# A change to a kernel

A Trainium2 kernel in raw Bass. Each change is traced through the code before it is run; then its result is given, and at the end why.

## The inputs

From the reference program:

~~~python
D_MODEL = 1024
BATCH = 1
SEQ = 256
DEPTH = 1
DEC_BATCH = 8
DEC_SEQ = 1
PAST_LEN = 1024
PAGE_SIZE = 128
GDN_HEADS = 8
GDN_DK = 64
GDN_DV = 64
GDN_CONV = 4
GDN_CHUNK = 64
GDN_QKV = 2 * GDN_HEADS * GDN_DK + GDN_HEADS * GDN_DV
DSA_HEADS = 8
DSA_KV_HEADS = 4
DSA_DH = 64
IDX_HEADS = 4
IDX_DIM = 64
TOPK_MAX = 256
Q_BLOCK = 128
MEM_LEN = 256
MEM_HEADS = 4
MEM_DH = 128
N_BRANCH = 3
BRANCH_W = 512
N_EXPERTS = 32
TOP_K = 4
D_FF = 1024
SWIGLU_LIMIT = 7.0
SWIGLU_ALPHA = 1.702
MOE_BLOCK = 128
EPS = 1e-6
SPLITS = (GDN_QKV, GDN_HEADS * GDN_DV, GDN_HEADS, GDN_HEADS,
          DSA_HEADS * DSA_DH, DSA_KV_HEADS * DSA_DH, DSA_KV_HEADS * DSA_DH,
          IDX_HEADS * IDX_DIM, IDX_DIM, IDX_HEADS,
          MEM_HEADS * MEM_DH, N_BRANCH * D_MODEL)
D_IN = sum(SPLITS)
kernel_name = "hybrid_gdn_dsa_mem_moe_step"
F32 = jnp.float32
gather_rows = jax.vmap(_rows)
~~~

The reference program's inputs, by name, type and shape:

~~~text
x_prompt: float32 [1, 256, 1024]
x_sample: float32 [8, 1, 1024]
cache_k: float32 [1, 80, 128, 4, 64]
cache_v: float32 [1, 80, 128, 4, 64]
cache_k_idx: float32 [1, 80, 128, 64]
cache_mem_k: float32 [1, 8, 256, 4, 128]
cache_mem_v: float32 [1, 8, 256, 4, 128]
state_gdn: float32 [1, 8, 8, 64, 64]
state_conv: float32 [1, 8, 3, 1536]
page_table: int32 [8, 8]
mem_prompt: float32 [1, 256, 1024]
norm_attn: float32 [1, 1024]
w_in: float32 [1, 1024, 6996]
conv_w: float32 [1, 4, 1536]
gdn_a_log: float32 [1, 8]
gdn_dt_bias: float32 [1, 8]
gdn_norm: float32 [1, 64]
norm_mem: float32 [1, 1024]
w_mem_kv: float32 [1, 1024, 1024]
w_branch: float32 [1, 3, 512, 1024]
w_out: float32 [1, 1024, 1024]
norm_ffn: float32 [1, 1024]
w_router: float32 [1, 1024, 32]
b_router: float32 [1, 32]
w_gate_up: float32 [1, 32, 1024, 2048]
b_gate_up: float32 [1, 32, 2048]
w_down: float32 [1, 32, 1024, 1024]
b_down: float32 [1, 32, 1024]
norm_final: float32 [1024]
~~~

## The kernel

This version passes the check below. Parts that the changes do not touch are left out, as marked.

~~~python
from contextlib import ExitStack
import concourse.bass as bass
from concourse import mybir
F32 = mybir.dt.float32
I32 = mybir.dt.int32
ALU = mybir.AluOpType
ACT = mybir.ActivationFunctionType
AX = mybir.AxisListType.X
P = 128
D = 1024
KD = D // P
NP, NS = 256, 8
NT = NP + NS
TOK = [(0, P), (P, P), (NP, NS)]
PAST, PAGE, NPAGES, NPOOL = 1024, 128, 8, 80
L = PAST + 1
NEG = -1e30
TAKEN = -3e38
# ... lines 19 to 26 stand in the diff
C_QKV, C_Z, C_B, C_A, C_DQ, C_DK, C_IQ, C_IK, C_IW, C_MQ, C_G = (
    0, 1536, 2048, 2056, 2064, 2576, 3088, 3344, 3408, 3412, 3924)
# ... lines 29 to 34 left out
RING_END = CHUNKS * 2048
PT0 = RING_END
HT0 = PT0 + NTILES * NT
# ... lines 38 to 43 stand in the diff
        ("sv_ps", 1), ("xT_ps", 8), ("memT_ps", 8), ("sidx_scores", 1), ("iw_ps", 1), ("sc8_ps", 1),
        ("iscore_ps", 2), ("mkT_ps", 4), ("tok_ps", 3), ("PTm_ps", 1), ("smv_step", 8),
        ("s64_ps", 1), ("PT64_ps", 1), ("sv_step", 8), ("cstate_ps", 1), ("crow_ps", 1),
# ... lines 47 to 53 stand in the diff
        ("smk_ready", 16), ("sm_exp", 1), ("sk_ready", 32), ("sa_exp", 1), ("csig_ready", 12),
        ("softplus_ready", 1), ("qksq_ready", 8), ("qkroot_ready", 8), ("eG_ready", 1),
        ("EG_ready", 4), ("gam_ready", 2), ("osq_ready", 4), ("oroot_ready", 4), ("root2_ready", 3),
        ("h2T_ready", 8), ("pexp_ready", 3), ("root3_ready", 3),
# ... lines 58 to 77 left out
def program(nc, x_prompt, x_sample, cache_k, cache_v, cache_k_idx, cache_mem_k, cache_mem_v,
# ... lines 79 to 84 left out
    with ctx:
        A = ctx.enter_context(nc.sbuf_tensor("arena", [P, ARENA], F32))
        def sb(name, cols, dt=F32):
            return ctx.enter_context(nc.sbuf_tensor(name, [P, cols], dt))
        sems = {}
        def S(name):
            if name in SHARED:
                name = SHARED[name][0]
            if name not in sems:
                sems[name] = ctx.enter_context(nc.semaphore(name))
            return sems[name]
        def after(name, count):
            return S(name), SHARED[name][1] + count
        def area(at, *shape):
            n = 1
            for s in shape:
                n *= s
            v = A[:, at:at + n]
            if len(shape) == 2:
                v = v.rearrange("p (a b) -> p a b", a=shape[0])
            if len(shape) == 3:
                v = v.rearrange("p (a b c) -> p a b c", a=shape[0], b=shape[1])
            return v
        bank = [ctx.enter_context(nc.psum_tensor(f"bank{i}", [P, 512], F32)) for i in range(8)]
        ident = sb("ident", P)
        blockones = sb("blockones", P)
        ones = sb("ones", P)
        before = sb("before", P)
# ... lines 113 to 115 left out
        strict = sb("strict", 64)
        level = sb("level", 6 * 64)
        headsel = sb("headsel", 512)
        seq64 = sb("seq64", 64)
# ... lines 120 to 126 stand in the diff
        svec = area(KT0, P)
        svT = sb("svT", 64)
        gnorm = sb("gnorm", 1)
        alog = sb("alog", 2)
# ... lines 131 to 185 left out
        X = area(Z0 + 7168, 2, 512)
# ... lines 187 to 206 left out
        acc = area(Z0 + 2112, 3, 1024)
        sgate = area(Z0 + 5184, 2, NT)
        gmul = area(Z0 + 5712, 2, NT)
# ... lines 210 to 237 stand in the diff
        npass = sb("npass", 4, I32)
        cntf = sb("cntf", 8)
        ring = area(0, CHUNKS, 2048)
        block = ctx.enter_context(nc.Block())
        def w_cols(w, c0, n):
            return w.rearrange("(k p) n -> p k n", p=P)[:, :, c0:c0 + n]
        pieces = [("idx", w_cols(w_in[0], C_IQ, 324), 324), ("dkv", w_cols(w_in[0], C_DK, 512), 512),
                  ("dq", w_cols(w_in[0], C_DQ, 512), 512), ("mq", w_cols(w_in[0], C_MQ, 512), 512),
                  ("mkw", w_cols(w_mem_kv[0], 0, 512), 512), ("mvw", w_cols(w_mem_kv[0], 512, 512), 512),
# ... lines 247 to 254 stand in the diff
            i = index[name]
            w = pieces[i][2]
# ... lines 257 to 259 left out
        def wait_piece(eng, name):
            i = index[name]
            eng.wait_ge(S(f"slot{i % RING_SLOTS}_loaded"), 16 * (i // RING_SLOTS + 1))
# ... lines 263 to 274 left out
        def wait_unit(eng, n):
            per = 16 * NPAGES
            got = sum(32 if units[m][0][0] == "m" else per for m in range(n % 3, n + 1, 3))
            eng.wait_ge(S(f"kv{n % 3}_loaded"), got)
# ... lines 279 to 298 left out
        def _(sp):
            sp.dma_start(xraw[:, 0:2, :], x_prompt[0].rearrange("(a p) d -> p a d", p=P)).then_inc(S("x_loaded"), 16)
            sp.dma_start(xraw[0:NS, 2, :], x_sample.rearrange("b o d -> (b o) d")).then_inc(S("x_loaded"), 16)
            sp.dma_start(memraw, mem_prompt[0].rearrange("(a p) d -> p a d", p=P)).then_inc(S("x_loaded"), 16)
            for i, (name, src, w) in enumerate(pieces):
                if i >= RING_SLOTS:
                    old = pieces[i - RING_SLOTS][0]
                    if old in n_proj:
                        sp.wait_ge(S("proj_done"), n_proj[old])
                    else:
                        sp.wait_ge(S("br_ps"), 8 * int(old[-2 if old[0] == "g" else -1]) + (4 if old[0] == "g" and old[-1] == "0" else 8))
                done = S(f"slot{i % RING_SLOTS}_loaded")
                if name[0:2] == "br":
                    src = w_branch[0, int(name[2])]
                    if name != "br1":
                        sp.dma_start(piece_view(name), src.rearrange("(c p) n -> p c n", p=P)).then_inc(done, 16)
                    else:
                        rows = src.rearrange("(t u j d) n -> u d t j n", t=2, u=2, j=2)
                        for u in range(2):
                            for t in range(2):
                                ins = sp.dma_start(piece_view(name)[u * 64:u * 64 + 64, 2 * t:2 * t + 2, :], rows[u][:, t])
# ... lines 320 to 343 stand in the diff
            sp.wait_ge(S("out_written"), 32)
        @block.gpsimd
        def _(pool):
            n = [0]
            def link(ins):
                n[0] += 1
                ins.then_inc(S("pool_done"), 1)
                pool.wait_ge(S("pool_done"), n[0])
# ... lines 352 to 367 left out
            pool.sem_inc(S("ident_ready"), 1)
# ... lines 369 to 405 left out
            pool.sem_inc(S("consts_ready"), 1)
# ... lines 407 to 434 left out
            pool.wait_ge(*after("sv_step", NS))
# ... lines 436 to 453 left out
            pool.dma_start(acc[:, 0:2, :], x_prompt[0].rearrange("(a p) d -> p a d", p=P)).then_inc(S("xagain_loaded"), 16)
            pool.dma_start(acc[0:NS, 2, :], x_sample.rearrange("b o d -> (b o) d")).then_inc(S("xagain_loaded"), 16)
            pool.dma_start(gffn, norm_ffn[0].partition_broadcast(P)).then_inc(S("moe_small"), 16)
# ... lines 457 to 464 stand in the diff
        def _(act):
            n = [0]
            def link(ins):
                n[0] += 1
                ins.then_inc(S("act_done"), 1)
                act.wait_ge(S("act_done"), n[0])
            def signal(ins, name):
                ins.then_inc(S(name), 1)
# ... lines 473 to 479 left out
            act.sem_inc(S("root_ready"), 1)
# ... lines 481 to 516 left out
            for dst_p, dst_s, t in ((k_prompt, k_sample, ktok), (v_prompt, v_sample, vtok)):
                act.dma_start(dst_p[0, 0].rearrange("(a p) h d -> p a (h d)", p=P), t[:, 0:2, :]).then_inc(S("act_stored"), 16)
                act.dma_start(dst_s[0].rearrange("b o h d -> (b o) (h d)"), t[0:NS, 2, :]).then_inc(S("act_stored"), 16)
            act.dma_start(kidx_prompt[0, 0].rearrange("(a p) d -> p a d", p=P), iktok[:, 0:2, :]).then_inc(S("act_stored"), 16)
            act.dma_start(kidx_sample[0].rearrange("b o d -> (b o) d"), iktok[0:NS, 2, :]).then_inc(S("act_stored"), 16)
# ... lines 522 to 590 left out
            for j, (c0, w) in enumerate(TOK):
                act.wait_ge(*after("x1_ready", 2 * (j + 1)))
                link(act.activation(sqs2[0:w, :], acc[0:w, j, :], ACT.Square, accum_out=ssq[0:w, j:j + 1]))
                signal(act.activation(rinv[0:w, j:j + 1], ssq[0:w, j:j + 1], ACT.Sqrt, bias=eps[0:w, :], scale=1.0 / D), "root2_ready")
            for k in range(KD):
                act.wait_ge(*after("h2T_ps", k + 1))
# ... lines 597 to 621 stand in the diff
                signal(act.activation(rinv[0:w, j:j + 1], ssq[0:w, j:j + 1], ACT.Sqrt, bias=eps[0:w, :], scale=1.0 / D), "root3_ready")
            act.wait_ge(S("act_stored"), 16 * 8)
        @block.tensor
        def _(pe):
            def mm(out, lhsT, rhs, start=True, stop=True, **kw):
                return pe.matmul(out, lhsT, rhs, start=start, stop=stop, **kw)
            def tr(out, in_, m):
                return pe.transpose(out, in_, ident[0:m, 0:m])
            pe.wait_ge(S("ident_ready"), 1)
            pe.wait_ge(S("small_loaded"), 112)
            tr(bank[7][:, 0:64], svec[0:64, :], 64).then_inc(S("sv_ps"), 1)
# ... lines 633 to 709 left out
            for a, (c0, w) in enumerate(TOK):
# ... lines 711 to 715 left out
                tr(bank[7][0:w, 0:64], proj[0:64, IK, c0:c0 + w], 64).then_inc(S("tok_ps"), 1)
# ... lines 717 to 781 left out
            def key_scores(m):
                b, t, hf = m // 4, (m // 2) % 2, m % 2
# ... lines 784 to 786 left out
                mm(bank[6 + hf][0:64, :], QdT[:, b * 2 + t, :], ktbuf[(16 + m) % 3], m < 2, False).then_inc(S("sk_used"), 1)
            for m in range(32):
                b, t, hf = m // 4, (m // 2) % 2, m % 2
# ... lines 790 to 823 left out
            tr(bank[1][0:8, 0:64], pnew[0:64, :], 64).then_inc(S("PT64_ps"), 1)
# ... lines 825 to 877 left out
            for a in range(2):
                for h in range(8):
                    r = slice((h % 2) * 64, (h % 2) * 64 + 64)
                    for nn in range(2):
                        cs = slice(a * P + nn * 64, a * P + nn * 64 + 64)
                        o = slice(nn * 64, nn * 64 + 64)
                        half = slice((h // 2) * 64, (h // 2) * 64 + 64)
# ... lines 885 to 986 left out
            for nb in range(3):
                wait_piece(pe, f"br{nb}")
                wb = piece_view(f"br{nb}")
                for d in range(KD):
                    hf = d // 4
                    if d % 4 == 0:
                        wait_piece(pe, f"g{nb}{hf}")
# ... lines 994 to 1006 left out
            for hf in range(2):
                wait_piece(pe, f"wo{hf}")
# ... lines 1009 to 1015 left out
            for k in range(KD):
                if k >= 4:
                    pe.wait_ge(*after("h2T_ready", k - 3))
                for j, (c0, w) in enumerate(TOK):
# ... lines 1020 to 1033 stand in the diff
            mm(bank[6][:, NE:2 * NE], ones[:, :], sel[:, 0, :], False, True)
            mm(bank[6][0:NS, 2 * NE:3 * NE], before[0:NS, 0:NS], sel[0:NS, 2, :], True, False)
            mm(bank[6][0:NS, 2 * NE:3 * NE], ones[:, 0:NS], sel[:, 0, :], False, False)
            mm(bank[6][0:NS, 2 * NE:3 * NE], ones[:, 0:NS], sel[:, 1, :], False, True)
            mm(bank[6][0:1, 3 * NE:4 * NE], ones[:, 0:1], sel[:, 0, :], True, False)
            mm(bank[6][0:1, 3 * NE:4 * NE], ones[:, 0:1], sel[:, 1, :], False, False)
# ... lines 1040 to 1046 stand in the diff
            for j, (c0, w) in enumerate(TOK):
                for hf in range(2):
                    if i >= 2:
                        pe.wait_ge(*after("bd_added", i - 1))
                    mm(bank[i % 2][0:w, :], probT[0:NE, c0:c0 + w], bdn[0:NE, hf * 512:(hf + 1) * 512]).then_inc(S("bd_ps"), 1)
                    i += 1
# ... lines 1053 to 1106 stand in the diff
            def link(ins):
                n[0] += 1
                ins.then_inc(S("ve_done"), 1)
                ve.wait_ge(S("ve_done"), n[0])
            def signal(ins, name):
                ins.then_inc(S(name), 1)
            def bc(ap, *shape):
                return ap.to_broadcast(list(shape))
# ... lines 1115 to 1125 left out
                signal(ve.tensor_scalar(hT[:, k, :], bank[k][:, 0:NT], svT[:, k:k + 1], None, ALU.mult), "hT_ready")
            for k in range(KD):
# ... lines 1128 to 1134 stand in the diff
            for l in range(6):
                link(ve.tensor_scalar(lv_i[:, :], xc_i[:, :], l, None, ALU.logical_shift_right))
                link(ve.tensor_scalar(level[:, l * 64:(l + 1) * 64], lv_i[:, :], 1, None, ALU.is_equal))
# ... lines 1138 to 1140 left out
            for i in range(4):
                s0 = (i % 2) * 64
                for h in range(2):
                    at = Z0 + 9216 + i
# ... lines 1145 to 1159 left out
            for a in range(2):
                ve.wait_ge(*after("iscore_ps", a + 1))
                for i in range(4):
# ... lines 1163 to 1167 left out
                    if i == 3:
                        ve.sem_inc(S("iscore_read"), 1)
# ... lines 1170 to 1183 left out
            def scale(i):
# ... lines 1185 to 1216 left out
            for h in range(4):
                at = Z0 + 4096 + h * 33
# ... lines 1219 to 1224 left out
            for t in range(2):
                for u in range(2):
                    for j in range(2):
                        at = Z0 + 3072 + t * 64 + 4 * t + 2 * u + j
# ... lines 1229 to 1268 left out
            ve.sem_inc(S("so_read"), 3)
# ... lines 1270 to 1277 left out
            ve.sem_inc(S("crow_ready"), 1)
# ... lines 1279 to 1329 left out
            for a in range(2):
                for w, cols in ((0, Gcols), (1, becols)):
# ... lines 1332 to 1335 left out
                    if w == 0:
# ... lines 1337 to 1339 left out
                        ve.sem_inc(S("row_read"), 1)
                        signal(ve.tensor_tensor(g3, g3, incl[:, :].unsqueeze(1).to_broadcast([P, 8, 64]), ALU.add), "gdiff_ready")
                    else:
# ... lines 1343 to 1345 left out
                        ve.sem_inc(S("row_read"), 1)
# ... lines 1347 to 1460 left out
            for hf in range(2):
                for j, (c0, w) in enumerate(TOK):
                    ve.wait_ge(S("x1_ps"), hf * 3 + j + 1)
                    link(ve.tensor_tensor(acc[0:w, j, hf * 512:(hf + 1) * 512], acc[0:w, j, hf * 512:(hf + 1) * 512],
                                          bank[hf * 3 + j][0:w, :], ALU.add))
            ve.sem_inc(S("x1_ready"), 6)
# ... lines 1467 to 1473 stand in the diff
                ve.wait_ge(*after("logit_ps", 3))
                lg = logit[0:w, j, :]
                link(ve.tensor_tensor(lg, bank[4][0:w, j * NE:(j + 1) * NE], brt[0:w, :], ALU.add))
# ... lines 1477 to 1482 left out
                link(ve.tensor_scalar(cntf[0:w, 5:6], cntf[0:w, 4:5], -1.0, float(TOPK), ALU.mult, ALU.add))
                link(ve.tensor_tensor_scan(cum, ones[0:w, 0:NE], eq, 0.0, ALU.mult, ALU.add))
                link(ve.tensor_scalar(cum, cum, cntf[0:w, 5:6], None, ALU.is_le))
                link(ve.tensor_tensor(eq, eq, cum, ALU.mult))
# ... lines 1487 to 1503 stand in the diff
            link(ve.reduce_sum(cntf[0:1, 6:7], cntf[0:1, 1:MAX_PASSES], AX))
            signal(ve.tensor_scalar(npass[0:1, 0:1], cntf[0:1, 6:7], 1.0, None, ALU.add), "passes_known")
            ve.wait_ge(*after("probT_ps", 1))
            signal(ve.tensor_copy(probT[0:NE, :], bank[7][0:NE, 0:NT]), "probT_ready")
            i = 0
            for j, (c0, w) in enumerate(TOK):
                for hf in range(2):
                    ve.wait_ge(*after("bd_ps", i + 1))
                    signal(ve.tensor_tensor(acc[0:w, j, hf * 512:(hf + 1) * 512], acc[0:w, j, hf * 512:(hf + 1) * 512],
                                            bank[i % 2][0:w, :], ALU.add), "bd_added")
                    i += 1
# ... lines 1515 to 1575 stand in the diff
                ve.wait_ge(*after("root3_ready", j + 1))
                link(ve.reciprocal(rinv[0:w, j:j + 1], rinv[0:w, j:j + 1]))
                signal(ve.scalar_tensor_tensor(out=acc[0:w, j, :], in0=acc[0:w, j, :], scalar=rinv[0:w, j:j + 1], in1=gfin[0:w, :],
# ... lines 1579 to 1602 left out
~~~

## The check

Each version is built for the chip and then run in the instruction-level simulator with its race detector on. The run must end, and the outputs must be finite and agree with the reference within bounds. A version can fail by a data race, a semaphore race, a deadlock, NaN or inf, wrong values, a read of memory that it has not written, or a refusal by the build. The simulator fills memory that was never written with NaN and refuses most reads of bytes that still belong to an earlier tile. The race detector takes semaphore waits and drains, with what follows from them, as order. Queue order serves between TensorE's matmuls and transposes, except in the row-tile case below; on another engine it does not order a compute instruction's write after an earlier compute instruction's read, whatever the distance. It also counts as data races, when nothing orders them, two engines on one PSUM bank and 32-partition quadrant, reads included; two matmuls from different row tiles of one tiling mode into one bank and quadrant; and two Pool instructions in which different Q7 cores both read or both write the same 16 partitions, the cores being counted from each operand's start partition. A wait on an engine's compute instruction covers its earlier compute instructions. Most reads of SBUF or PSUM bytes last written under another tensor's name are refused, padding included.

## Change 1, to the kernel above

~~~diff
--- before.py
+++ after.py
@@ -19,8 +19,9 @@
 EPS = 1e-6
 NE, TOPK, FF = 32, 4, 1024
 SLOTS = 64
-PAIRS = NE // 2
+HALF = FF // 2
 CHUNKS = 12
+DN = CHUNKS - KD
 LIMIT, ALPHA = 7.0, 1.702
 TOP_PROMPT, TOP_SAMPLE = 64, 256
 MAX_PASSES = -(-NT // SLOTS)
@@ -38,6 +39,8 @@
 OT0 = HT0 + KD * NT
 Z0 = OT0 + 12 * NT
 ARENA = Z0 + 12064
+PROB0 = Z0 + 7424
+SCOL0 = PROB0 + 3 * (NE + 1)
 assert KT0 + 1536 <= RING_END
 ORDERS = {
     "te_steps": [
@@ -47,7 +50,7 @@
         ("qksum_ps", 8), ("bg_ps", 1), ("G_ps", 1), ("GT_ps", 1), ("EG_ps", 4), ("BEs_ps", 1),
         ("row_ps", 4), ("kk_ps", 2), ("kvtok_ps", 2), ("ksr_ps", 1), ("uw_ps", 2), ("kS_ps", 1),
         ("vnr_ps", 1), ("outer_ps", 4), ("so_ps", 1), ("osum_ps", 4), ("h2T_ps", 8),
-        ("logit_ps", 3), ("bgu_ps", 1), ("rank_ps", 1), ("probT_ps", 1), ("bd_ps", 6),
+        ("logit_ps", 3), ("rank_ps", 1), ("probT_ps", 1), ("bd_ps", 6),
     ],
     "act_steps": [
         ("root_ready", 1), ("relu32_ready", 3), ("mkT_ready", 4), ("tok_ready", 3),
@@ -120,7 +123,7 @@
         seq64t = sb("seq64t", 8)
         head32 = sb("head32", 32)
         seq32t = sb("seq32t", 8)
-        iota_slot = sb("iota_slot", SLOTS)
+        iota_slot = sb("iota_slot", P)
         eps = sb("eps", 1)
         xc_i, ec_i, lv_i, slot_i = (area(KT0 + 128 + 64 * i, 64).bitcast(I32) for i in range(4))
         ptab = sb("ptab", 64, I32)
@@ -210,28 +213,27 @@
         M0 = PT0
         h2 = area(M0, 3, 1024)
         h2T = area(M0 + 3072, KD, NT)
-        xg = area(M0 + 5184, KD, 128)
-        actT = area(M0 + 6208, 8, 64)
-        gb = area(M0 + 6720, 8, 64)
-        sg = area(M0 + 7232, 8, 64)
-        ub = area(M0 + 7744, 8, 64)
-        yT = area(M0 + 8256, KD, 128)
-        yr = area(M0 + 9280, 1024)
-        Sg = area(M0 + 10304, 3, 2, 64)
-        Sw = area(M0 + 10688, 3, 2, 64)
-        SwT = area(M0 + 11072, NT)
+        xgT = area(M0 + 5184, 4, P)
+        xgs = area(M0 + 5696, HALF)
+        gate = area(M0 + 6208, HALF)
+        up = area(M0 + 6720, HALF)
+        sig = area(M0 + 7232, HALF)
+        actT = area(M0 + 7744, 4, P)
+        yx = area(M0 + 8256, HALF)
+        Sg = area(M0 + 8768, 3, SLOTS)
+        Sw = area(M0 + 8960, 3, P)
+        SwT = area(M0 + 9344, NT)
+        brow = area(M0 + 9616, 2 * FF)
         gffn = area(Z0 + 10540, 1024)
         gfin = area(M0 + 12368, 1024)
         assert M0 + 13392 <= Z0, (M0 + 13392, Z0)
         bdn = area(Z0 + 6400, 1024)
-        bgr = area(Z0 + 7424, 4, 128)
-        bguT = area(Z0 + 7936, 512)
         wr = area(Z0 + 8448, KD, NE)
         brt = area(Z0 + 8704, NE)
         logit = area(Z0 + 8736, 3, NE)
-        prob = area(Z0 + 8832, 3, NE)
+        prob = area(PROB0, 3, NE + 1)
         sel = area(Z0 + 8928, 3, NE)
-        slotcol = area(Z0 + 9024, 3, NE)
+        slotcol = area(SCOL0, 3, NE + 1)
         probT = area(Z0 + 9120, NT)
         rt = area(Z0 + 9384, 4, NE)
         sqs2 = area(Z0 + 9512, 1024)
@@ -247,8 +249,8 @@
                   ("q", w_cols(w_in[0], 0, 512), 512), ("k", w_cols(w_in[0], 512, 512), 512),
                   ("v", w_cols(w_in[0], 1024, 512), 512), ("z", w_cols(w_in[0], C_Z, 528), 528)]
         for n in range(3):
-            gate = [(f"g{n}{hf}", w_cols(w_in[0], C_G + n * D + hf * 512, 512), 512) for hf in range(2)]
-            pieces += [gate[0], (f"br{n}", None, None), gate[1]]
+            gates = [(f"g{n}{hf}", w_cols(w_in[0], C_G + n * D + hf * 512, 512), 512) for hf in range(2)]
+            pieces += [gates[0], (f"br{n}", None, None), gates[1]]
         pieces += [("wo0", w_cols(w_out[0], 0, 512), 512), ("wo1", w_cols(w_out[0], 512, 512), 512)]
         index = {name: i for i, (name, _, _) in enumerate(pieces)}
         def piece_view(name):
@@ -320,24 +322,35 @@
                                 ins.then_inc(S("br1_part") if (u, t) != (1, 1) else done, 16)
                 else:
                     sp.dma_start(piece_view(name), src).then_inc(done, 16)
+            def load_gate_up(v, e):
+                for j in range(KD):
+                    sp.wait_ge(S("gu_free"), v * KD + (j + 1))
+                    sp.dma_start(ring[:, j, :], w_gate_up[0, bass.DynSlice(e, 1), j * P:(j + 1) * P, :]
+                                 .rearrange("o p n -> (o p) n")).then_inc(S(f"chunk{j}_loaded"), 16)
+                sp.wait_ge(S("bias_ps"), v + 1)
+                sp.dma_start(brow[0:1, :], b_gate_up[0, bass.DynSlice(e, 1)]).then_inc(S("brow_loaded"), 16)
+            def load_down(v, e):
+                for j in range(DN):
+                    sp.wait_ge(S("dn_free"), v * DN + (j + 1))
+                    r0 = j * 2 * P
+                    sp.dma_start(ring[:, KD + j, :].rearrange("p (c n) -> p c n", c=2),
+                                 w_down[0, bass.DynSlice(e, 1), r0:r0 + 2 * P, :]
+                                 .rearrange("o (c p) n -> p (o c) n", p=P)).then_inc(S(f"chunk{KD + j}_loaded"), 16)
             sp.wait_ge(S("x1_ps"), 6)
-            sp.sem_inc(S("ring_free"), CHUNKS)
+            sp.sem_inc(S("gu_free"), KD)
+            sp.sem_inc(S("dn_free"), DN)
+            sp.sem_inc(S("bias_ps"), 1)
             sp.wait_ge(*after("passes_known", 1))
             passes = sp.value_load(npass[0:1, 0:1], min_val=1, max_val=MAX_PASSES)
             with sp.Fori(0, passes) as q:
-                with sp.Fori(0, PAIRS) as p:
-                    for half in range(2):
-                        e = sp.snap(p * 2 + half)
-                        for j in range(CHUNKS):
-                            sp.wait_ge(S("ring_free"), (q * NE + p * 2 + half) * CHUNKS + j + 1)
-                            if j < KD:
-                                sp.dma_start(ring[:, j, :], w_gate_up[0, bass.DynSlice(e, 1), j * P:(j + 1) * P, :]
-                                             .rearrange("o p n -> (o p) n")).then_inc(S(f"chunk{j}_loaded"), 16)
-                            else:
-                                r0 = (j - KD) * 2 * P
-                                sp.dma_start(ring[:, j, :].rearrange("p (c n) -> p c n", c=2),
-                                             w_down[0, bass.DynSlice(e, 1), r0:r0 + 2 * P, :]
-                                             .rearrange("o (c p) n -> p (o c) n", p=P)).then_inc(S(f"chunk{j}_loaded"), 16)
+                v0 = sp.snap(q * NE)
+                load_gate_up(v0, 0)
+                with sp.Fori(0, NE - 1) as e:
+                    v = sp.snap(q * NE + e)
+                    e1 = sp.snap(e + 1)
+                    load_gate_up(v + 1, e1)
+                    load_down(v, e)
+                load_down(v0 + (NE - 1), NE - 1)
             sp.wait_ge(*after("y_ready", 3))
             sp.dma_start(y_prompt[0].rearrange("(a p) d -> p a d", p=P), acc[:, 0:2, :]).then_inc(S("out_written"), 16)
             sp.dma_start(y_sample.rearrange("b o d -> (b o) d"), acc[0:NS, 2, :]).then_inc(S("out_written"), 16)
@@ -457,8 +470,6 @@
             pool.dma_start(brt, b_router[0].partition_broadcast(P)).then_inc(S("moe_small"), 16)
             pool.dma_start(wr, w_router[0].rearrange("(k p) n -> p k n", p=P)).then_inc(S("moe_small"), 16)
             pool.dma_start(bdn[0:NE, :], b_down[0]).then_inc(S("moe_small"), 16)
-            pool.dma_start(bgr, b_gate_up[0].rearrange("e (m c) -> (e m) c", c=P).rearrange("(g r) c -> r g c", r=P))\
-                .then_inc(S("moe_small"), 16)
             pool.wait_ge(S("x1_ps"), 6)
             pool.dma_start(gfin, norm_final.partition_broadcast(P)).then_inc(S("gfin_loaded"), 16)
         @block.scalar
@@ -597,25 +608,41 @@
                 signal(act.activation(h2T[:, k, :], bank[k % 4][:, 0:NT], ACT.Copy), "h2T_ready")
             for j, (c0, w) in enumerate(TOK):
                 act.wait_ge(S("lmax_ready"), j + 1)
-                signal(act.activation(prob[0:w, j, :], logit[0:w, j, :], ACT.Exp, bias=cntf[0:w, j:j + 1]), "pexp_ready")
+                signal(act.activation(prob[0:w, j, 0:NE], logit[0:w, j, :], ACT.Exp, bias=cntf[0:w, j:j + 1]), "pexp_ready")
             act.wait_ge(*after("passes_known", 1))
             passes = act.value_load(npass[0:1, 0:1], min_val=1, max_val=MAX_PASSES)
+            act.sem_inc(S("xgT_ready"), 1)
+            def rows_out(g):
+                act.wait_ge(S("xg_ps"), g + 1)
+                act.activation(xgs, bank[0][:, :], ACT.Copy).then_inc(S("xgs_ready"), 1)
+            def columns_out(g):
+                act.wait_ge(S("xgT_ps"), g + 1)
+                act.activation(xgT, bank[1][:, :].rearrange("p (a b) -> p a b", a=4), ACT.Copy).then_inc(S("xgT_ready"), 1)
+            def sigmoid(v):
+                act.wait_ge(S("gate_clipped"), v + 1)
+                act.activation(sig, gate, ACT.Sigmoid, scale=ALPHA).then_inc(S("moe_sig"), 1)
+            def act_out(v):
+                act.wait_ge(S("actT_ps"), v + 1)
+                act.activation(actT, bank[5][:, :].rearrange("p (a b) -> p a b", a=4), ACT.Copy).then_inc(S("actT_ready"), 1)
+            def y_out(v):
+                act.wait_ge(S("y_ps"), v + 1)
+                act.activation(yx, bank[4][:, :], ACT.Copy).then_inc(S("yx_ready"), 1)
             with act.Fori(0, passes) as q:
-                with act.Fori(0, PAIRS) as p:
-                    it = q * PAIRS + p
-                    act.wait_ge(S("xg_ps"), it + 1)
-                    for j in range(2):
-                        act.activation(xg[:, 4 * j:4 * j + 4, :], bank[j][:, :].rearrange("p (a b) -> p a b", a=4), ACT.Copy)\
-                            .then_inc(S("xg_ready"), 1)
-                    for half in range(2):
-                        act.wait_ge(S("gate_clipped"), it * 2 + half + 1)
-                        act.activation(sg, gb, ACT.Sigmoid, scale=ALPHA).then_inc(S("moe_sig"), 1)
-                        act.wait_ge(S("ring_free"), (it * 2 + half + 2) * CHUNKS)
-                        act.activation(yT[:, :, half * 64:half * 64 + 64],
-                                       bank[4][:, :].rearrange("p (a b) -> p a b", a=8), ACT.Copy).then_inc(S("yT_ready"), 1)
-                    act.wait_ge(S("y_ps"), it + 1)
-                    for j in range(2):
-                        act.activation(yr[:, j * 512:(j + 1) * 512], bank[j][:, :], ACT.Copy).then_inc(S("yr_ready"), 1)
+                v0, g0 = act.snap(q * NE), act.snap(q * (NE + 1))
+                rows_out(g0)
+                columns_out(g0)
+                rows_out(g0 + 1)
+                sigmoid(v0)
+                columns_out(g0 + 1)
+                with act.Fori(0, NE - 1) as e:
+                    v, g = act.snap(q * NE + e), act.snap(q * (NE + 1) + e)
+                    act_out(v)
+                    rows_out(g + 2)
+                    sigmoid(v + 1)
+                    columns_out(g + 2)
+                    y_out(v)
+                act_out(v0 + (NE - 1))
+                y_out(v0 + (NE - 1))
             for j, (c0, w) in enumerate(TOK):
                 act.wait_ge(*after("acc_final", 1))
                 link(act.activation(sqs2[0:w, :], acc[0:w, j, :], ACT.Square, accum_out=ssq[0:w, j:j + 1]))
@@ -1020,14 +1047,11 @@
                     last = tr(bank[k % 4][:, c0:c0 + w], h2[0:w, j, k * P:(k + 1) * P], w)
                 last.then_inc(S("h2T_ps"), 1)
             pe.wait_ge(*after("h2T_ready", KD))
-            pe.wait_ge(S("moe_small"), 16 * 5)
+            pe.wait_ge(S("moe_small"), 16 * 4)
             for j, (c0, w) in enumerate(TOK):
                 for k in range(KD):
                     last = mm(bank[4][0:w, j * NE:(j + 1) * NE], h2T[:, k, c0:c0 + w], wr[:, k, :], k == 0, k == KD - 1)
                 last.then_inc(S("logit_ps"), 1)
-            for g in range(4):
-                last = tr(bank[5][:, g * P:(g + 1) * P], bgr[:, g, :], P)
-            last.then_inc(S("bgu_ps"), 1)
             pe.wait_ge(S("sel_ready"), 3)
             mm(bank[6][:, 0:NE], before[:, :], sel[:, 0, :])
             mm(bank[6][:, NE:2 * NE], before[:, :], sel[:, 1, :], True, False)
@@ -1040,7 +1064,7 @@
             mm(bank[6][0:1, 3 * NE:4 * NE], ones[0:NS, 0:1], sel[0:NS, 2, :], False, True).then_inc(S("rank_ps"), 1)
             pe.wait_ge(S("prob_ready"), 3)
             for j, (c0, w) in enumerate(TOK):
-                last = tr(bank[7][0:NE, c0:c0 + w], prob[0:w, j, :], w)
+                last = tr(bank[7][0:NE, c0:c0 + w], prob[0:w, j, 0:NE], w)
             last.then_inc(S("probT_ps"), 1)
             pe.wait_ge(*after("probT_ready", 1))
             i = 0
@@ -1053,54 +1077,92 @@
             pe.wait_ge(*after("bd_added", 6))
             pe.wait_ge(*after("passes_known", 1))
             passes = pe.value_load(npass[0:1, 0:1], min_val=1, max_val=MAX_PASSES)
+            pe.sem_inc(S("SwT_ps"), 1)
+            half_rows = (slice(0, SLOTS), slice(SLOTS, P))
+            def gather(g):
+                pe.wait_ge(S("Sg_ready"), g + 1)
+                for j, (c0, w) in enumerate(TOK):
+                    for hf in range(2):
+                        last = mm(bank[0][half_rows[hf], :], Sg[0:w, j, :], h2[0:w, j, hf * HALF:(hf + 1) * HALF], j == 0, j == 2)
+                last.then_inc(S("xg_ps"), 1)
+            def transpose_tokens(g):
+                pe.wait_ge(S("xgs_ready"), g + 1)
+                pe.wait_ge(S("xgT_ready"), g + 1)
+                for j in range(4):
+                    last = tr(bank[1][:, j * P:(j + 1) * P], xgs[:, j * P:(j + 1) * P], P)
+                last.then_inc(S("xgT_ps"), 1)
+            def gate_up(v, g, between):
+                pe.wait_ge(S("xgT_ready"), g + 2)
+                pe.wait_ge(S("brow_loaded"), (v + 1) * 16)
+                quarters = [(m // 2, m % 2, m * HALF) for m in range(4)]
+                for gu, hf, c0 in quarters:
+                    last = mm(bank[2 + gu][half_rows[hf], :], ones[0:1, 0:SLOTS], brow[0:1, c0:c0 + HALF], True, False)
+                last.then_inc(S("bias_ps"), 1)
+                for k in range(KD):
+                    pe.wait_ge(S(f"chunk{k}_loaded"), (v + 1) * 16)
+                    for gu, hf, c0 in quarters:
+                        last = mm(bank[2 + gu][half_rows[hf], :], xgT[:, k % 4, (k // 4) * SLOTS:(k // 4 + 1) * SLOTS],
+                                  ring[:, k, c0:c0 + HALF], False, k == KD - 1)
+                    last.then_inc(S("gu_free"), 1)
+                    if k in between:
+                        between[k]()
+            def transpose_act(v):
+                pe.wait_ge(S("act_ready"), v + 1)
+                pe.wait_ge(S("SwT_ready"), v + 1)
+                for j in range(4):
+                    last = tr(bank[5][:, j * P:(j + 1) * P], gate[:, j * P:(j + 1) * P], P)
+                last.then_inc(S("actT_ps"), 1)
+            def transpose_choice(v):
+                pe.wait_ge(S("Sw_ready"), v + 1)
+                pe.wait_ge(S("actT_ready"), v + 1)
+                for j, (c0, w) in enumerate(TOK):
+                    last = tr(bank[5][:, c0:c0 + w], Sw[0:w, j, :], w)
+                last.then_inc(S("SwT_ps"), 1)
+            def down(v):
+                pe.wait_ge(S("actT_ready"), v + 1)
+                pe.wait_ge(S("yx_ready"), v + 1)
+                for k in range(KD):
+                    if k % 2 == 0:
+                        pe.wait_ge(S(f"chunk{KD + k // 2}_loaded"), (v + 1) * 16)
+                    for hf in range(2):
+                        c0 = (k % 2) * D + hf * HALF
+                        last = mm(bank[4][half_rows[hf], :], actT[:, k % 4, (k // 4) * SLOTS:(k // 4 + 1) * SLOTS],
+                                  ring[:, KD + k // 2, c0:c0 + HALF], k == 0, k == KD - 1)
+                        if k == KD - 1 and hf == 1:
+                            last.then_inc(S("y_ps"), 1)
+                        elif k % 2 == 1 and hf == 1:
+                            last.then_inc(S("dn_free"), 1)
+                pe.sem_inc(S("dn_free"), 1)
+            def spread(v, j):
+                c0, w = TOK[j]
+                if j == 0:
+                    pe.wait_ge(S("yx_ready"), v + 1)
+                    pe.wait_ge(S("SwT_ready"), v + 1)
+                pe.wait_ge(S("y_added"), v * 6 + (2 * j + 1))
+                for hf in range(2):
+                    mm(bank[6 + hf][0:w, :], SwT[half_rows[hf], c0:c0 + w], yx[half_rows[hf], :]).then_inc(S("add_ps"), 1)
             with pe.Fori(0, passes) as q:
-                with pe.Fori(0, PAIRS) as p:
-                    it = pe.snap(q * PAIRS + p)
-                    pe.wait_ge(S("slots_built"), it + 1)
-                    pe.wait_ge(S("yr_ready"), it * 2)
-                    for d in range(KD):
-                        for j, (c0, w) in enumerate(TOK):
-                            last = mm(bank[d // 4][:, (d % 4) * P:(d % 4 + 1) * P], h2[0:w, j, d * P:(d + 1) * P],
-                                      Sg[0:w, j, :, :].rearrange("p a b -> p (a b)"), j == 0, j == 2)
-                    last.then_inc(S("xg_ps"), 1)
-                    pe.wait_ge(S("SwT_ready"), it)
-                    for j, (c0, w) in enumerate(TOK):
-                        last = tr(bank[5][:, c0:c0 + w], Sw[0:w, j, :, :].rearrange("p a b -> p (a b)"), w)
-                    last.then_inc(S("SwT_ps"), 1)
-                    pe.wait_ge(S("xg_ready"), it * 2 + 2)
-                    for half in range(2):
-                        loaded = pe.snap((it * 2 + half + 1) * 16)
-                        pe.wait_ge(S("act_ready"), it * 2 + half)
-                        for k in range(KD):
-                            pe.wait_ge(S(f"chunk{k}_loaded"), loaded)
-                            for m in range(16):
-                                last = mm(bank[2 + m // 8][:, (m % 8) * 64:(m % 8) * 64 + 64],
-                                          ring[:, k, m * P:(m + 1) * P], xg[:, k, half * 64:half * 64 + 64],
-                                          k == 0 and m % 8 == 0, k == KD - 1, skip_group_check=True)
-                            last.then_inc(S("ring_free"), 1)
-                        pe.wait_ge(S("act_ready"), it * 2 + half + 1)
-                        pe.wait_ge(S("yT_ready"), it * 2 + half)
-                        for m in range(8):
-                            if m % 2 == 0:
-                                pe.wait_ge(S(f"chunk{KD + m // 2}_loaded"), loaded)
-                            for d in range(KD):
-                                last = mm(bank[4][:, d * 64:(d + 1) * 64],
-                                          ring[:, KD + m // 2, (m % 2) * D + d * P:(m % 2) * D + (d + 1) * P],
-                                          actT[:, m, :], m == 0 and d == 0, m == 7, skip_group_check=True)
-                            if m % 2 == 1:
-                                last.then_inc(S("ring_free"), 1)
-                    pe.wait_ge(S("yT_ready"), it * 2 + 2)
-                    for d in range(KD):
-                        last = tr(bank[d // 4][:, (d % 4) * P:(d % 4 + 1) * P], yT[:, d, :], P)
-                    last.then_inc(S("y_ps"), 1)
-                    pe.wait_ge(S("yr_ready"), it * 2 + 2)
-                    pe.wait_ge(S("SwT_ready"), it + 1)
-                    i = 0
-                    for j, (c0, w) in enumerate(TOK):
-                        for hf in range(2):
-                            pe.wait_ge(S("y_added"), it * 6 + max(i - 1, 0))
-                            mm(bank[6 + i % 2][0:w, :], SwT[:, c0:c0 + w], yr[:, hf * 512:(hf + 1) * 512]).then_inc(S("add_ps"), 1)
-                            i += 1
+                v0, g0 = pe.snap(q * NE), pe.snap(q * (NE + 1))
+                gather(g0)
+                transpose_tokens(g0)
+                gate_up(v0, g0, {6: lambda: gather(g0 + 1)})
+                transpose_tokens(g0 + 1)
+                with pe.Fori(0, NE - 1) as e:
+                    v, g = pe.snap(q * NE + e), pe.snap(q * (NE + 1) + e)
+                    transpose_act(v)
+                    gate_up(v + 1, g + 1, {0: lambda: spread(v, 0), 1: lambda: spread(v, 1), 2: lambda: spread(v, 2),
+                                           4: lambda: transpose_choice(v), 6: lambda: gather(g + 2)})
+                    transpose_tokens(g + 2)
+                    down(v)
+                last_v = v0 + (NE - 1)
+                transpose_act(last_v)
+                for j in range(3):
+                    spread(last_v, j)
+                transpose_choice(last_v)
+                down(last_v)
+            last_v = pe.snap(passes * NE)
+            for j in range(3):
+                spread(last_v, j)
         @block.vector
         def _(ve):
             n = [0]
@@ -1128,7 +1190,8 @@
                 ve.wait_ge(*after("memT_ps", k + 1))
                 signal(ve.tensor_scalar(memT[:, k, :], bank[k][:, 0:NP], svT[:, 8 + k:9 + k], None, ALU.mult), "memT_ready")
             ve.wait_ge(S("consts_ready"), 1)
-            link(ve.tensor_copy(iota_slot[:, :], slot_i[:, :]))
+            link(ve.tensor_copy(iota_slot[:, 0:SLOTS], slot_i[:, :]))
+            link(ve.tensor_copy(iota_slot[:, SLOTS:P], slot_i[:, :]))
             ve.wait_ge(S("consts_ready"), 1)
             link(ve.tensor_scalar(ec_i[:, :], ec_i[:, :], 63, None, ALU.bitwise_and))
             link(ve.tensor_tensor(xc_i[:, :], xc_i[:, :], ec_i[:, :], ALU.bitwise_xor))
@@ -1467,7 +1530,7 @@
             for j, (c0, w) in enumerate(TOK):
                 ve.wait_ge(*after("root2_ready", j + 1))
                 link(ve.reciprocal(rinv[0:w, j:j + 1], rinv[0:w, j:j + 1]))
-                ve.wait_ge(S("moe_small"), 16 * 5)
+                ve.wait_ge(S("moe_small"), 16 * 4)
                 signal(ve.scalar_tensor_tensor(out=h2[0:w, j, :], in0=acc[0:w, j, :], scalar=rinv[0:w, j:j + 1], in1=gffn[0:w, :],
                                                op0=ALU.mult, op1=ALU.mult), "h2_ready")
             for j, (c0, w) in enumerate(TOK):
@@ -1487,17 +1550,15 @@
                 signal(ve.tensor_tensor(sel[0:w, j, :], gt, eq, ALU.add), "sel_ready")
                 ve.wait_ge(S("sel_ready"), j + 1)
                 ve.wait_ge(*after("pexp_ready", j + 1))
-                link(ve.tensor_tensor(prob[0:w, j, :], prob[0:w, j, :], sel[0:w, j, :], ALU.mult))
-                link(ve.reduce_sum(cntf[0:w, 6:7], prob[0:w, j, :], AX))
+                link(ve.tensor_tensor(prob[0:w, j, 0:NE], prob[0:w, j, 0:NE], sel[0:w, j, :], ALU.mult))
+                link(ve.reduce_sum(cntf[0:w, 6:7], prob[0:w, j, 0:NE], AX))
                 link(ve.reciprocal(cntf[0:w, 7:8], cntf[0:w, 6:7]))
-                signal(ve.tensor_scalar(prob[0:w, j, :], prob[0:w, j, :], cntf[0:w, 7:8], None, ALU.mult), "prob_ready")
-            ve.wait_ge(*after("bgu_ps", 1))
-            link(ve.tensor_copy(bguT, bank[5][:, :]))
+                signal(ve.tensor_scalar(prob[0:w, j, 0:NE], prob[0:w, j, 0:NE], cntf[0:w, 7:8], None, ALU.mult), "prob_ready")
             ve.wait_ge(*after("rank_ps", 1))
             for j, (c0, w) in enumerate(TOK):
-                link(ve.tensor_scalar(slotcol[0:w, j, :], bank[6][0:w, j * NE:(j + 1) * NE], 1.0, None, ALU.add))
-                link(ve.tensor_tensor(slotcol[0:w, j, :], slotcol[0:w, j, :], sel[0:w, j, :], ALU.mult))
-                link(ve.tensor_scalar(slotcol[0:w, j, :], slotcol[0:w, j, :], -1.0, None, ALU.add))
+                link(ve.tensor_scalar(slotcol[0:w, j, 0:NE], bank[6][0:w, j * NE:(j + 1) * NE], 1.0, None, ALU.add))
+                link(ve.tensor_tensor(slotcol[0:w, j, 0:NE], slotcol[0:w, j, 0:NE], sel[0:w, j, :], ALU.mult))
+                link(ve.tensor_scalar(slotcol[0:w, j, 0:NE], slotcol[0:w, j, 0:NE], -1.0, None, ALU.add))
             link(ve.reduce_max(cntf[0:1, 0:1], bank[6][0:1, 3 * NE:4 * NE], AX))
             for m in range(1, MAX_PASSES):
                 link(ve.tensor_scalar(cntf[0:1, m:m + 1], cntf[0:1, 0:1], float(m * SLOTS), None, ALU.is_gt))
@@ -1515,61 +1576,84 @@
             ve.wait_ge(*after("bd_added", 6))
             ve.wait_ge(*after("passes_known", 1))
             passes = ve.value_load(npass[0:1, 0:1], min_val=1, max_val=MAX_PASSES)
+            link(ve.memset(prob[:, :, NE:NE + 1], 0.0))
+            link(ve.memset(slotcol[:, :, NE:NE + 1], -1.0))
+            link(ve.memset(yx, 0.0))
+            ve.memset(SwT, 0.0).then_inc(S("SwT_ready"), 1)
+            ve.sem_inc(S("yx_ready"), 1)
+            ve.sem_inc(S("y_added"), 1)
+            tiles_of = ((slice(0, 2), P), (slice(2, 3), NS))
+            def column(at, j, w, e):
+                nj = j.stop - j.start
+                return A[0:w, bass.DynSlice(e + (at + j.start * (NE + 1)), nj, NE + 1 if nj > 1 else 1)]
+            def choice(e):
+                for j, w in tiles_of:
+                    nj = j.stop - j.start
+                    ve.tensor_tensor(Sg[0:w, j, :], iota_slot[0:w, 0:SLOTS].unsqueeze(1).to_broadcast([w, nj, SLOTS]),
+                                     bc(column(SCOL0, j, w, e).unsqueeze(2), w, nj, SLOTS), ALU.is_equal).then_inc(S("Sg_step"), 1)
+            def choice_ready(g):
+                ve.wait_ge(S("Sg_step"), g * 2 + 2)
+                ve.sem_inc(S("Sg_ready"), 1)
+            def weighted_choice(v, e):
+                ve.wait_ge(S("SwT_ps"), v + 1)
+                for j, w in tiles_of:
+                    nj = j.stop - j.start
+                    ve.tensor_tensor(Sw[0:w, j, :], iota_slot[0:w, :].unsqueeze(1).to_broadcast([w, nj, P]),
+                                     bc(column(SCOL0, j, w, e).unsqueeze(2), w, nj, P), ALU.is_equal).then_inc(S("Sw_step"), 1)
+                ve.wait_ge(S("Sw_step"), v * 4 + 2)
+                for j, w in tiles_of:
+                    nj = j.stop - j.start
+                    ve.tensor_tensor(Sw[0:w, j, :], Sw[0:w, j, :], bc(column(PROB0, j, w, e).unsqueeze(2), w, nj, P), ALU.mult)\
+                        .then_inc(S("Sw_step"), 1)
+                ve.wait_ge(S("Sw_step"), v * 4 + 4)
+                ve.sem_inc(S("Sw_ready"), 1)
+            def SwT_out(v):
+                ve.wait_ge(S("SwT_ps"), v + 2)
+                ve.tensor_copy(SwT, bank[5][:, 0:NT]).then_inc(S("SwT_ready"), 1)
+            def activation(v):
+                ve.wait_ge(S("gu_free"), v * KD + 2 * KD)
+                ve.tensor_scalar(gate, bank[2][:, :], LIMIT, None, ALU.min).then_inc(S("gate_clipped"), 1)
+                ve.tensor_scalar(up, bank[3][:, :], LIMIT, -LIMIT, ALU.min, ALU.max).then_inc(S("up_clipped"), 1)
+                ve.wait_ge(S("up_clipped"), v + 1)
+                ve.wait_ge(S("moe_sig"), v + 1)
+                ve.scalar_tensor_tensor(out=gate, in0=up, scalar=1.0, in1=gate, op0=ALU.add, op1=ALU.mult)\
+                    .then_inc(S("gated"), 1)
+                ve.wait_ge(S("gated"), v + 1)
+                ve.tensor_tensor(gate, gate, sig, ALU.mult).then_inc(S("act_ready"), 1)
+            def add_outputs(v):
+                for j, (c0, w) in enumerate(TOK):
+                    for hf in range(2):
+                        at = acc[0:w, j, hf * HALF:(hf + 1) * HALF]
+                        ve.wait_ge(S("add_ps"), v * 6 + (2 * j + hf + 1))
+                        ve.tensor_tensor(at, at, bank[6 + hf][0:w, :], ALU.add).then_inc(S("y_added"), 1)
             with ve.Fori(0, passes) as q:
-                with ve.Fori(0, PAIRS) as p:
-                    it = ve.snap(q * PAIRS + p)
-                    ve.wait_ge(S("SwT_ps"), it)
-                    for j, w in ((slice(0, 2), P), (slice(2, 3), NS)):
-                        nj = j.stop - j.start
-                        for ee in range(2):
-                            at = Z0 + 9024 + j.start * NE
-                            sc = A[0:w, bass.DynSlice(p * 2 + (at + ee), 1 if nj == 1 else nj, 1 if nj == 1 else NE)]
-                            ve.tensor_tensor(Sg[0:w, j, ee, :], iota_slot[0:w, :].unsqueeze(1).to_broadcast([w, nj, 64]),
-                                             bc(sc.unsqueeze(2), w, nj, 64), ALU.is_equal).then_inc(S("Sg_step"), 1)
-                    ve.wait_ge(S("Sg_step"), it * 4 + 4)
-                    for j, w in ((slice(0, 2), P), (slice(2, 3), NS)):
-                        nj = j.stop - j.start
-                        for ee in range(2):
-                            at = Z0 + 8832 + j.start * NE
-                            pr = A[0:w, bass.DynSlice(p * 2 + (at + ee), 1 if nj == 1 else nj, 1 if nj == 1 else NE)]
-                            ve.tensor_tensor(Sw[0:w, j, ee, :], Sg[0:w, j, ee, :], bc(pr.unsqueeze(2), w, nj, 64), ALU.mult)\
-                                .then_inc(S("Sw_step"), 1)
-                    ve.wait_ge(S("Sw_step"), it * 4 + 4)
-                    ve.sem_inc(S("slots_built"), 1)
-                    ve.wait_ge(S("SwT_ps"), it + 1)
-                    ve.wait_ge(S("add_ps"), it * 6)
-                    ve.tensor_copy(SwT, bank[5][:, 0:NT]).then_inc(S("SwT_ready"), 1)
-                    for half in range(2):
-                        eb = p * 32 + (Z0 + 7936 + 16 * half)
-                        g_b = A[:, bass.DynSlice(eb, 8)]
-                        u_b = A[:, bass.DynSlice(eb + 8, 8)]
-                        ve.wait_ge(S("ring_free"), (it * 2 + half + 1) * CHUNKS + KD)
-                        ve.tensor_tensor(gb, bank[2][:, :].rearrange("p (a b) -> p a b", a=8), bc(g_b.unsqueeze(2), P, 8, 64),
-                                         ALU.add).then_inc(S("gb_step"), 1)
-                        ve.wait_ge(S("gb_step"), (it * 2 + half) * 2 + 1)
-                        ve.tensor_scalar(gb, gb, LIMIT, None, ALU.min).then_inc(S("gate_clipped"), 1)
-                        ve.tensor_tensor(ub, bank[3][:, :].rearrange("p (a b) -> p a b", a=8), bc(u_b.unsqueeze(2), P, 8, 64),
-                                         ALU.add).then_inc(S("ub_step"), 1)
-                        ve.wait_ge(S("ub_step"), (it * 2 + half) * 2 + 1)
-                        ve.tensor_scalar(ub, ub, LIMIT, -LIMIT, ALU.min, ALU.max).then_inc(S("ub_step"), 1)
-                        ve.wait_ge(S("ub_step"), (it * 2 + half) * 2 + 2)
-                        ve.wait_ge(S("moe_sig"), it * 2 + half + 1)
-                        ve.scalar_tensor_tensor(out=gb, in0=ub, scalar=1.0, in1=gb, op0=ALU.add, op1=ALU.mult)\
-                            .then_inc(S("gb_step"), 1)
-                        ve.wait_ge(S("gb_step"), (it * 2 + half) * 2 + 2)
-                        ve.tensor_tensor(actT, gb, sg, ALU.mult).then_inc(S("act_ready"), 1)
-                        ve.wait_ge(S("act_ready"), it * 2 + half + 1)
-                    i = 0
-                    for j, (c0, w) in enumerate(TOK):
-                        for hf in range(2):
-                            ve.wait_ge(S("add_ps"), it * 6 + i + 1)
-                            ve.tensor_tensor(acc[0:w, j, hf * 512:(hf + 1) * 512], acc[0:w, j, hf * 512:(hf + 1) * 512],
-                                             bank[6 + i % 2][0:w, :], ALU.add).then_inc(S("y_added"), 1)
-                            i += 1
-                    ve.wait_ge(S("y_added"), it * 6 + 6)
+                v0, g0 = ve.snap(q * NE), ve.snap(q * (NE + 1))
+                choice(0)
+                choice_ready(g0)
+                ve.wait_ge(S("xg_ps"), g0 + 1)
+                choice(1)
+                choice_ready(g0 + 1)
+                activation(v0)
+                with ve.Fori(0, NE - 1) as e:
+                    v, g = ve.snap(q * NE + e), ve.snap(q * (NE + 1) + e)
+                    add_outputs(v)
+                    weighted_choice(v, e)
+                    ve.wait_ge(S("xg_ps"), g + 2)
+                    choice(e + 2)
+                    choice_ready(g + 2)
+                    SwT_out(v)
+                    activation(v + 1)
+                last_v = v0 + (NE - 1)
+                add_outputs(last_v)
+                weighted_choice(last_v, NE - 1)
+                SwT_out(last_v)
+                ve.wait_ge(S("SwT_ready"), last_v + 2)
                 ve.tensor_scalar(slotcol[:, 0:2, :], slotcol[:, 0:2, :], -float(SLOTS), None, ALU.add).then_inc(S("next_pass"), 1)
                 ve.tensor_scalar(slotcol[0:NS, 2, :], slotcol[0:NS, 2, :], -float(SLOTS), None, ALU.add).then_inc(S("next_pass"), 1)
                 ve.wait_ge(S("next_pass"), q * 2 + 2)
+            last_v = ve.snap(passes * NE)
+            add_outputs(last_v)
+            ve.wait_ge(S("y_added"), last_v * 6 + 7)
             ve.sem_inc(S("acc_final"), 1)
             ve.wait_ge(S("gfin_loaded"), 16)
             for j, (c0, w) in enumerate(TOK):
~~~

### Trace

1. Hunks in order.
 - Constants: `HALF=512`, `DN=4`, `PROB0=Z0+7424`, `SCOL0=PROB0+99`; `bgu_ps` dropped; `iota_slot` widened to 128.
 - Arena: new `xgT, xgs, gate, up, sig, actT, yx, Sg, Sw, SwT, brow`; `prob` and `slotcol` get a 33rd column.
 - SP: `load_gate_up`, `load_down`, semaphores `gu_free`, `dn_free`, `bias_ps`, `brow_loaded`.
 - Pool: the `bgr` load is removed, so `moe_small` is 4×16.
 - ACT: `rows_out`, `columns_out`, `sigmoid`, `act_out`, `y_out` on banks 0, 1, 5, 4.
 - PE: `gather` bank 0, token transposes bank 1, `gate_up` banks 2/3, `down` bank 4, transposes bank 5, `spread` banks 6/7.
 - VE: choices, clipping, delayed adds, and sentinels at column 32.

2. Space. From M0: xgT 5184–5696, xgs –6208, gate –6720, up –7232, sig –7744, actT –8256, yx –8768, Sg –8960, Sw –9344, SwT –9608, brow 9616–11664, below gfin at 12368. `prob` covers Z0+7424–7523 and `slotcol` –7622; `bdn` ends at 7424 and `wr` starts at 8448. No overlap, and all of it is under the one name `arena`.

3. Sentinel column. `choice(e + 2)` with e=30 reads column 32. `link(ve.memset(slotcol[:, :, NE:NE + 1], -1.0))` writes it, and later passes only lower it, so the extra gather gives zeros. `column` has stride 33 for two tiles, 1 for one. `iota_slot` is filled by two linked copies. Nothing is read unwritten here.

4. Gather, bank 0. PE waits `Sg_ready` g+1. VE incremented it after `Sg_step` reached 2g+2. Is bank 0 free at gather(g+2)? `transpose_tokens(g+1)` earlier waited `xgs_ready` g+2, so ACT has read it. Is Sg free? VE waits `xg_ps` g+2 before `choice(e+2)`. At q=1, choice(0) has no such wait, but `activation(31)` waited for `gu_free` 31*8+16, and gather(32) sits at k=6, before that count's k=7 matmul. MATMULs complete in program order, as the Trainium skill's TensorE page says, so this closes.

5. xgT. Initially `xgT_ready` is 1. `transpose_tokens(0)` needs 1, `gate_up(0,0)` needs 2, `transpose_tokens(1)` needs 2. At q=1, g=33 needs 34 = 1+33 copies. `columns_out(g+1)` overwrites xgT only after `xgT_ps`, which PE issues behind gate_up(g). Slices `k % 4` and `(k // 4) * SLOTS` match the halves stacked on partitions 0–63 and 64–127.

6. gate_up. The bias matmuls start all four half banks; later ones use start False. `brow` is one partition, with K=1 against `ones[0:1, 0:SLOTS]`. Reload for v=1 waits `bias_ps` 2 = SP's 1 plus expert 0's. Banks 2/3 are rewritten only after `act_ready` v+1 in `transpose_act`, behind VE's clip reads. K=1 then K=128 into one quadrant: these differ in tile size rather than sitting at different row positions of one mode.

7. VE activation. v=0 waits `gu_free` 16 = 8+8. `up_clipped`, `moe_sig` and `gated` order each read after its write. `gate` is overwritten at v+1 only after gate_up(v+1), which follows PE's transpose of the old `gate`.

8. Bank 5. `transpose_act(v)` needs `SwT_ready` v+1 (memset 1, then one per SwT_out). `transpose_choice(v)` needs `actT_ready` v+1. `SwT_out(v)` needs `SwT_ps` v+2, where 1 came from `pe.sem_inc`. spread(v) precedes transpose_choice(v) on PE, so SwT's old value has been consumed.

9. Spread and adds. At v=0, `yx` and `SwT` are zeros from memsets. PE waits `y_added` 6v+2j+1: 1, 3, 5 at v=0; 7, 9, 11 at v=1. VE adds six per v. The final spread(32·passes) adds the last expert, and VE then waits 6·last_v+7. Row tile 0 writes bank 6 only and row tile 64 bank 7 only, so row tiles never share a bank. VE's repeated add on `acc` is ordered through PE's `y_added` wait and `add_ps`.

10. Cycle check. SP: gate 0, gate 1, down 0, gate 2, down 1. PE: gate_up 0, gate_up 1, down 0, gate_up 2. Gate 1 needs only gate_up 0; down 0's chunks follow. VE's choice(e+2) comes before gather(g+2) at k=6, and ACT's `rows_out(g+2)` before `sigmoid(v+1)`. No cycle; the counts for e=15 are the same with v=15. The last trip, e=30, uses g+2=32 and v+1=31.

11. Chunk release for the gate side: `last.then_inc(S("gu_free"), 1)` sits on the reading matmul itself. Down side: k=1,3,5 carry `then_inc(S("dn_free"), 1)`. k=7's last matmul carries `y_ps` instead, and then stands `pe.sem_inc(S("dn_free"), 1)` with no wait between. Is that increment a completion signal for chunk 11?

12. SP at load_down(1), j=3, waits `dn_free` 8 = 4 initial + 3 attached + 1 from that line, then overwrites `ring[:, 11, :]`. The Trainium skill's PSUM page states that a sequencer-only semaphore op waits only for earlier instructions to be dispatched, not completed. So the fourth increment can land while the k=6,7 matmuls still read chunk 11. It can even fill the count for chunk 10, or meet the wait of 5 in place of k=1's.

13. Does another wait cover it? SP's preceding `load_gate_up(2)` needs `gu_free` 24 and `bias_ps` 3, both reached in gate_up(1), before down(0) on PE. `y_ps` is awaited by ACT only, and nothing after it reaches SP before this DMA. The other increments of this form come after a completion wait, as in `choice_ready` (`Sg_step` then `sem_inc`), or guard nothing just read, like the initial `pe.sem_inc(S("SwT_ps"), 1)`. The check's rule that a wait on an engine's compute instruction covers its earlier compute instructions would close this only if `sem_inc` counts as such an instruction; the printed lines do not show it.

14. Weighing. Data layout, counts and slot reuse all close. The one open place is the bare `pe.sem_inc` on `dn_free`, first exercised at the reload for expert 1. The forecast is a data race between the DMA write of chunk 11 and the k=6/7 matmul reads. The same line seen as a semaphore race is the next possibility, and a pass follows if the increment is held behind the matmuls.

Verdict before the run: it fails with a data race (chance of passing: 45 in 100).

### Result

The version failed with a semaphore race.

~~~text
SemaphoreRace: PE (I-6315) increments semaphore 110:dn_free from 7 to 8 and is not ordered after SP (I-8382)'s wait for it >= 5, which can be met by PE (I-6299) (incremented it to 5) and also by this update: on hardware the wait may pass after either.
~~~

## Trying a fix

Steps 11 and 12 found it. `pe.sem_inc(S("dn_free"), 1)` makes 7 into 8 without following the matmuls, so it can meet SP's wait for 5 before k=1's increment. Chunk 11's release must rest on its last reader; `y_ps` already sits there, so SP can await that without stalling PE.

~~~diff
--- before.py
+++ after.py
@@ -332,5 +332,8 @@
             def load_down(v, e):
                 for j in range(DN):
-                    sp.wait_ge(S("dn_free"), v * DN + (j + 1))
+                    if j < DN - 1:
+                        sp.wait_ge(S("dn_free"), v * (DN - 1) + (j + 1))
+                    else:
+                        sp.wait_ge(S("y_ps"), v)
                     r0 = j * 2 * P
                     sp.dma_start(ring[:, KD + j, :].rearrange("p (c n) -> p c n", c=2),
@@ -339,5 +342,5 @@
             sp.wait_ge(S("x1_ps"), 6)
             sp.sem_inc(S("gu_free"), KD)
-            sp.sem_inc(S("dn_free"), DN)
+            sp.sem_inc(S("dn_free"), DN - 1)
             sp.sem_inc(S("bias_ps"), 1)
             sp.wait_ge(*after("passes_known", 1))
@@ -1133,5 +1136,4 @@
                         elif k % 2 == 1 and hf == 1:
                             last.then_inc(S("dn_free"), 1)
-                pe.sem_inc(S("dn_free"), 1)
             def spread(v, j):
                 c0, w = TOK[j]
~~~

Every `dn_free` increment on PE now sits on a matmul, three per expert after SP's initial three. Chunk 11 for expert v waits for `y_ps` v, which the preceding `down` reaches with its last matmul; the next `y_ps` increment needs that reload. Expert 0's wait for 0 passes at once. The counts close across passes. The remaining risk is a second fault hidden so far in the long rewrite, such as one in a left-out part or the mixed row sizes. Chance of passing: 80 in 100.

The patched version passed the check.

The pass confirms that the three edits together satisfy the check; they were not run apart, nor was the patched version run on a chip. The patch cures the fault: `dn_free` now counts completed matmuls for chunks 8 to 10, and `y_ps` guards chunk 11. PE gains no wait and no load waits for a later event than intended, so no overlap of the change is given up. No other printed place needs the same mend.

## Why change 1 failed

The message rests on this rule: an increment that a wait did not count, but that could help to reach the waited value, is safe only when it is ordered after the wait or after the increments that the wait counted. The line `pe.sem_inc(S("dn_free"), 1)` has neither order.

A chip could be harmed: the PSUM page says a sequencer-only semaphore op waits only for earlier instructions to be dispatched. The DMA could then overwrite `ring[:, KD, :]` while k = 0 or 1 still reads it (not run). In the starting kernel every `ring_free` increment by PE sat on a matmul.

The trace in hindsight. Step 14 ranked "a data race between the DMA write of chunk 11 and the k=6/7 matmul reads" first and the semaphore race second, though step 12 had already noted that the increment could "meet the wait of 5 in place of k=1's". It did not ask which wait is exposed first.

The printed counts answered that: `load_down` for v = 1 waits for 5 at j = 0, before the 8 that guards chunk 11, and one semaphore takes both the matmul increments and the bare one. The uncertain increment therefore already spoils the wait for 5, a semaphore fault whatever the DMA then touches.

Step 13 left open whether a wait on the bare increment covers the earlier matmuls. The sequencer rule stated in step 12 says that on the chip it does not, and the message treats it the same way, so the 45 was too high. The data race named is the same line's consequence for chunk 11, not a second fault; the patched version lacks it, since SP waits there for `y_ps`, which k = 7's last matmul raises.

To carry over. When a change mixes increments attached to TensorE matmuls with a bare `sem_inc` on one semaphore, test every waited value, lowest first, for whether the bare increment could help to reach it while it is ordered neither after the wait nor after the increments that the wait counted. Put the completion count on the matmul itself, or put the bare increment behind a wait for the completion, as `choice_ready` does. Another reader of the same event can wait on the same count.
